# A change to a kernel

A Trainium2 kernel in raw Bass for eight cores. Each change is traced through the code before it is run; then its result is given, and at the end why.

## The inputs

From the reference program:

~~~python
D_MODEL = 1024
BATCH = 1
SEQ = 1024
DEPTH = 1
CHUNK = 64
Q_BLOCK = 128
HEAD_DIM = 64
N_SB_HEADS = 8
N_FOX_HEADS = 8
SB_WIDTH = N_SB_HEADS * HEAD_DIM
FOX_WIDTH = N_FOX_HEADS * HEAD_DIM
N_BRANCHES = 2
D_FF = 2816
CONV_WIDTH = 3
EPS = 1e-6
OFF_SB = 0
OFF_FOX = OFF_SB + 3 * SB_WIDTH
OFF_FORGET = OFF_FOX + 3 * FOX_WIDTH
OFF_GATE = OFF_FORGET + N_FOX_HEADS
IN_COLS = OFF_GATE + N_BRANCHES * D_MODEL
kernel_name = "hybrid_stickbreak_fox_convffn"
_drawn_inputs = setup_inputs
def setup_inputs(seed: int = 0) -> dict:
    key = jax.random.key(seed)
    ks = jax.random.split(key, 16)
    nrm = lambda k, shape, fan_in: jax.random.normal(k, shape, jnp.float32) * fan_in ** -0.5
    gain = lambda k, shape: 1.0 + 0.1 * jax.random.normal(k, shape, jnp.float32)
    return {
        "x": jax.random.normal(ks[0], (BATCH, SEQ, D_MODEL), jnp.float32),
        "g_mix": gain(ks[1], (DEPTH, D_MODEL)),
        "w_in": nrm(ks[2], (DEPTH, D_MODEL, IN_COLS), D_MODEL),
        "b_forget": jax.random.uniform(ks[3], (DEPTH, N_FOX_HEADS), jnp.float32, 1.0, 5.0),
        "b_gate": 0.01 * jax.random.normal(ks[4], (DEPTH, N_BRANCHES * D_MODEL), jnp.float32),
        "g_q": gain(ks[5], (DEPTH, HEAD_DIM)),
        "g_k": gain(ks[6], (DEPTH, HEAD_DIM)),
        "w_o_sb": nrm(ks[7], (DEPTH, SB_WIDTH, D_MODEL), SB_WIDTH),
        "w_o_fox": nrm(ks[8], (DEPTH, FOX_WIDTH, D_MODEL), FOX_WIDTH),
        "w_out": nrm(ks[9], (DEPTH, D_MODEL, D_MODEL), D_MODEL),
        "g_ffn": gain(ks[10], (DEPTH, D_MODEL)),
        "w_up": nrm(ks[11], (DEPTH, D_MODEL, 2 * D_FF), D_MODEL),
        "conv_w": nrm(ks[12], (DEPTH, CONV_WIDTH, 2 * D_FF), CONV_WIDTH),
        "conv_b": 0.01 * jax.random.normal(ks[13], (DEPTH, 2 * D_FF), jnp.float32),
        "w_down": nrm(ks[14], (DEPTH, D_FF, D_MODEL), D_FF),
    }
def setup_inputs(seed=0):
    import zlib
    import numpy as np
    out = dict(_drawn_inputs(seed))
    spreads = {}
    factors = {'b_gate': 25.936, 'g_q': 3.476, 'g_k': 3.37, 'conv_b': 8.0}
    for name, (base, spread) in spreads.items():
        noise = np.random.default_rng([zlib.crc32(name.encode()), seed]).standard_normal(out[name].shape)
        drawn = base * np.exp(spread * noise) if base else spread * noise
        out[name] = __import__('jax').numpy.asarray(drawn.astype(out[name].dtype))
    for name, factor in factors.items():
        out[name] = (out[name] * factor).astype(out[name].dtype)
    return out
~~~

## The kernel

This version passes the check below. Parts that the changes do not touch are left out, as marked.

~~~python
from contextlib import ExitStack
import concourse.bass as bass
from concourse import mybir
F32 = mybir.dt.float32
F32R = mybir.dt.float32r
ALU = mybir.AluOpType
ACT = mybir.ActivationFunctionType
NCORES = 8
P = 128
S = 1024
D = 1024
H = 8
# ... lines 13 to 16 left out
KT = D // P
TB = S // P
# ... lines 19 to 21 left out
T = P + HALO
OWN0 = S - T
PAIRS = H // 2
# ... lines 25 to 27 left out
SB, FX = 0, 1
# ... lines 29 to 38 left out
ORDER = [("v", SB, i) for i in range(4)]
ORDER += [("q", SB, p) for p in range(PAIRS - 1)]
for _p in range(PAIRS):
    ORDER += [("k", _p), ("q", FX, _p)] + [("q", SB, PAIRS - 1)] * (_p == 0)
ORDER += [("k", PAIRS)]
ORDER += [("v", FX, i) for i in range(4)]
for _p in range(3):
    ORDER += [("k", PAIRS + 1 + _p)] + [("gate", 3 * _p + j) for j in range(3)]
ORDER += [("gate", m) for m in range(9, 2 * KT)]
ORDER += [("branch", m) for m in range(KT)] + [("out", m) for m in range(KT)]
for _f in range(FT + DOWN_LAG):
    if _f < FT:
        ORDER += [("up", 0, _f), ("up", 1, _f)]
    if _f >= DOWN_LAG:
        ORDER += [("down", _f - DOWN_LAG)]
NW = len(ORDER)
WIDX = {key: w for w, key in enumerate(ORDER)}
Q_AT = {key[1:]: n for n, key in enumerate(key for key in ORDER if key[0] == "q")}
Q_GROUPS = [(SB, 0, PAIRS - 1), (SB, PAIRS - 1, PAIRS), (FX, 0, PAIRS)]
GATE_BANK = [0, 0, 1] * 3 + [m % 2 for m in range(2 * KT - 9)]
ITEMS = []
for _i in range(4):
    ITEMS += [("x", 2 * _i), ("w", _i), ("x", 2 * _i + 1)]
ITEMS += [("w", w) for w in range(4, NW)]
ITEM_OF_W = {n: i for i, (kind, n) in enumerate(ITEMS) if kind == "w"}
ITEM_OF_X = {n: i for i, (kind, n) in enumerate(ITEMS) if kind == "x"}
def whole(w):
    return ORDER[w][0] in ("q", "gate", "branch", "out", "up")
SPLIT = [w for w in range(NW) if not whole(w)]
FIRST_DOWN = SPLIT.index(WIDX["down", 0])
def slot_of(w):
    if whole(w):
        return None
    n = SPLIT.index(w)
    if n >= FIRST_DOWN:
        late = (n - FIRST_DOWN) % (KT + RING)
        return ("ring", (FIRST_DOWN + late - RING - 2) % RING) if late < RING else ("x", late - RING)
    if RING <= n < RING + 2:
        return ("keys", n - RING)
    return ("ring", n if n < RING else (n - RING - 2) % RING)
PREV = [max([u for u in range(w) if slot_of(u) and slot_of(u) == slot_of(w)], default=None) for w in range(NW)]
LATE_ITEM = [ITEM_OF_W[WIDX["out", RAWS]], ITEM_OF_W[WIDX["up", 0, 0]] + RAWS + 1]
LOAN_ITEM, LOAN_END = ITEM_OF_W[WIDX["v", FX, 0]], ITEM_OF_W[WIDX["gate", 14]]
RAW, _free = [], list(range(RAWS))
for _i in range(len(ITEMS)):
    if _i == LOAN_ITEM:
        LOAN = _free.pop(0)
    if _i == LOAN_END:
        _free.insert(0, LOAN)
    if _i in LATE_ITEM:
        _free.insert(0, RAWS + LATE_ITEM.index(_i))
    RAW.append(_free.pop(0))
    _free.append(RAW[-1])
RAW_PREV = [max([j for j in range(i) if RAW[j] == RAW[i]], default=None) for i in range(len(ITEMS))]
LOAN_PREV = max(j for j in range(LOAN_ITEM) if RAW[j] == LOAN)
RAW_FILLS = [sum(RAW[j] == RAW[i] for j in range(i + 1)) for i in range(len(ITEMS))]
def splitter(i):
# ... lines 96 to 102 stand in the diff
LOW_COUNT = [sum(splitter(j) == splitter(i) for j in range(i + 1)) for i in range(len(ITEMS))]
def unit_index(a):
    return a if a < SB_HALO else a - 1
def build(nc, xt, wall, cols_in, mats_in, hmask_in, pad_in, out):
    cum_dram = nc.dram_tensor("neg_cum_forget", (H, S), F32, kind="Internal").ap()
    with ExitStack() as ctx:
        def sb(name, shape, dt=F32):
            return ctx.enter_context(nc.sbuf_tensor(name, shape, dt))
        def ps(name):
            return ctx.enter_context(nc.psum_tensor(name, [P, 2 * HALF], F32))
        def sem(name):
            return ctx.enter_context(nc.semaphore(name))
        raw = [sb(f"raw{j}", [P, W])[:] for j in range(RAWS)]
        ring_h = [sb(f"ring_h{j}", [P, W], F32R) for j in range(RING)]
        ring_l = [sb(f"ring_l{j}", [P, W], F32R) for j in range(RING)]
        x_scaled = sb("own_x_scaled", [P, KT, T])
        xhl = sb("x_split", [P, KT, 2, S], F32R)
        v_t = sb("v_split", [P, TB * H * 2 * HD], F32R)
        v = v_t[:].rearrange("p (t h s d) -> p t h s d", t=TB, h=H, s=2)
        kk = sb("k_split", [P, 4, S], F32R)
        prob_t = sb("prob", [P, 3 * S])
        prob_buf = [prob_t[:, S * j:S * j + S] for j in range(3)]
        pt_t = sb("prob_turned", [P, 2 * KT * T], F32R)
        pt = pt_t[:, 0:4 * HALF].rearrange("p (f k s t) -> p f k s t", f=2, k=4, s=2)
        q_t = sb("q_split", [P, 2 * KT * T], F32R)
        qhl = q_t[:].rearrange("p (m e s t) -> p m e s t", m=PAIRS, e=2, s=2)
        wf = pt_t[:, 0:5 * KT * H].rearrange("p (k r h) -> p k r h", k=KT, r=5)
        pth = sb("halo_prob_turned", [P, TB, 2, HALO * H], F32R)
        rms_t = sb("token_scale", [P, KT * T])
        rms = rms_t[:, 0:S]
        stage_t = sb("stage", [P, KT * T])
        stage = [stage_t[:, HALF * c:HALF * c + HALF] for c in range(2)]
        o_t = sb("attn_out", [P, KT * T])
        o_full = o_t[:].rearrange("p (k t) -> p k t", k=KT)
        cum_t = sb("cum", [P, KT * T])
        cum = cum_t[:, 0:S]
        qf_t = sb("q_full", [P, PAIRS * T])
        qf = qf_t[:].rearrange("p (m t) -> p m t", m=PAIRS)
        norm = sb("norm", [P, PAIRS * T])
        otmp = sb("otmp", [P, 2 * P])
        otmp_h = sb("otmp_halo", [P, PAIRS, 2 * HALO])
        halo_q = sb("halo_queries", [P, 2, HALO_AT + P], F32R)
        rown = sb("own_scale", [P, T])
        cols = sb("cols", [P, NCOLS])
        mats = sb("mats", [P, 2, P])
# ... lines 148 to 156 left out
        gates_by = [t.rearrange("p (m b t) -> p m b t", m=n, b=2)[:, j] for t, n in (
            (prob_t[:, 3 * S - 6 * T:3 * S], 3), (qf_t[:], 2), (rms_t[:, 0:6 * T], 3)) for j in range(n)]
# ... lines 159 to 162 left out
        cum_halo = stage_t[0:2 * H, 0:S]
# ... lines 164 to 166 left out
        x_own = prob_t[:, 0:KT * T].rearrange("p (k t) -> p k t", k=KT)
# ... lines 168 to 180 left out
        halo_low = [prob_t[:, 2 * S:2 * S + HALF], norm[:, 0:HALF]]
        halo_z = [cum_t[0:2 * H, 0:S], sc[FX_HALO % 2][0:2 * H, :]]
        v_bank = [pjb[0], pjb[1], sc[0][:, 0:HALF], sc[0][:, HALF:], sc[1][:, 0:HALF], sc[1][:, HALF:], tp, pjb[0]]
        q_bank = {SB: [sc[1][:, 0:HALF], sc[1][:, HALF:], tp, pjb[1]], FX: [pjb[0]] * PAIRS}
# ... lines 185 to 195 left out
        own_scaled, q_scaled, q_high, q_low = (sem(n) for n in ("own_scaled", "q_scaled", "q_high", "q_low"))
# ... lines 197 to 208 left out
        hp_turned, hp_high, hp_low, hpv_done, hq_act, hq_dve, hq_picked, h_half, h_osum, h_odone = (sem(n) for n in (
            "hp_turned", "hp_high", "hp_low", "hpv_done", "hq_act", "hq_dve", "hq_picked", "h_half", "h_osum", "h_odone"))
        g_scaled, g_sig = sem("g_scaled"), sem("g_sig")
        y_mul, y_add = sem("y_mul"), sem("y_add")
        x_own_in, x2_done, x2_sq, ss_added, ss2, r2_ln, r2_done = (sem(n) for n in (
            "x_own_in", "x2_done", "x2_sq", "ss_added", "ss2", "r2_ln", "r2_done"))
# ... lines 215 to 218 left out
        def parts(w):
            kind, j = slot_of(w)
            if kind == "ring":
                return ring_h[j][:], ring_l[j][:]
            if kind == "keys":
# ... lines 224 to 227 left out
        def split_ready(eng, w):
            eng.wait_ge(*low_done(ITEM_OF_W[w]))
# ... lines 230 to 233 left out
        def norm_bank(p):
            return turn_bank[0] if p == PAIRS else pjb
        def heads_of(p):
            a = 2 * p if p < PAIRS else 2 * p + 1
            return a, a + 1
        def scores_of(a):
            return halo_z[(SB_HALO, FX_HALO).index(a)] if a in (SB_HALO, FX_HALO) else sc[a % 2][:]
        def halo_picked():
            return tp[:, 0:H * 33].rearrange("p (m e x) -> p m e x", e=2, x=33)[:, :, :, 0:32:8]
        def branch_of(a):
            return SB if a <= SB_HALO else FX
        def k_slot(a):
            u = unit_index(a)
            return 2 * (u // 2 % 2) + u % 2
        def k_split_at(a, c):
            u = unit_index(a)
            return 4 * (u // 2) + 2 * c + u % 2 + 1
        def rows_of(a):
            lo, hi = slice(0, HD), slice(HD, P)
            return (lo, hi) if unit_index(a) % 2 == 0 else (hi, lo)
        block = ctx.enter_context(nc.Block())
        @block.sync
        def _(sp):
            def load(i):
                j = RAW_PREV[i]
                if j is not None:
                    if splitter(j):
                        sp.wait_ge(*low_done(j))
                    else:
                        sp.wait_ge(w_used, ITEMS[j][1] + 1)
                    if ITEMS[j][0] == "x":
                        sp.wait_ge(squared, ITEMS[j][1] + 1)
                elif i >= RAWS:
                    sp.wait_ge(w_used, WIDX["out", 0] if RAW[i] == RAWS else WIDX["up", 0, 0])
                if i == LOAN_END:
                    sp.wait_ge(score_free, SB_HALO + H)
                kind, n = ITEMS[i]
                sp.dma_start(raw[RAW[i]], xt[n] if kind == "x" else wall[n]).then_inc(raw_in[RAW[i]], 16)
            sp.dma_start(cols[:], cols_in).then_inc(cols_sem, 16)
            for i in range(3):
                load(i)
            sp.dma_start(mats[:], mats_in[:, 0:2, :]).then_inc(mats_sem, 16)
            sp.dma_start(stage_t[:, 0:2 * P].rearrange("p (a b) -> p a b", a=2), mats_in[:, 2:4, :]).then_inc(masks_sem, 16)
            sp.dma_start(hmask[:], hmask_in).then_inc(masks_sem, 16)
            sp.dma_start(o_t[0:H, 0:S], pad_in).then_inc(pad_sem, 16)
            for i in range(3, len(ITEMS)):
# ... lines 280 to 288 stand in the diff
            sp.wait_ge(stored[1], 16)
        @block.gpsimd
        def _(pool):
            pool.memset(ones[:], 1.0).then_inc(ones_set, 1)
            pool.memset(halo_q[:].bitcast(F32), 0.0).then_inc(halo_q_set, 1)
            pool.wait_ge(mats_sem, 16)
            pool.tensor_copy(identr[:], ident).then_inc(const_r, 1)
            pool.wait_ge(masks_sem, 32)
            pool.tensor_copy(maskr[:], stage_t[:, 0:2 * P].rearrange("p (a b) -> p a b", a=2)).then_inc(const_r, 1)
            def halo_queries(p):
                pool.wait_ge(q_low, 3 if p >= PAIRS else 2 if p == PAIRS - 1 else 1)
                if p:
                    pool.wait_ge(halo_scored, p)
                else:
                    pool.wait_ge(halo_q_set, 1)
                for e in range(2):
                    at = halo_q[:, e, HALO_AT:HALO_AT + 64].rearrange("p (s k n) -> p s k n", s=2, n=8)[:, :, 0:HALO, 0]
                    o = pool.tensor_copy(at, qhl[:, p % PAIRS, e, :, 0:HALO].bitcast(F32))
                o.then_inc(halo_q_in, 1)
# ... lines 308 to 321 stand in the diff
                i = ITEM_OF_W[w]
                pe.wait_ge(raw_in[RAW[i]], 16 * RAW_FILLS[i])
                for kt in kts:
                    if ready:
                        ready(kt)
                    mm = pe.matmul(o[:, 0:T], raw[RAW[i]][:, kt * P:(kt + 1) * P], moving[:, kt, :], start=kt == first, stop=kt == last)
                return mm
            def v_step(o, t, kt, hi, lo, start, stop):
                xh, xl = (xhl[:, kt, s, t * P:(t + 1) * P] for s in range(2))
                pe.matmul(o, xh, hi, start=start, stop=False)
                pe.matmul(o, xh, lo, start=False, stop=False)
                return pe.matmul(o, xl, hi, start=False, stop=stop)
            def v_sb(t, kts):
                for kt in kts:
                    hi, lo = (a[:, HALF * (kt % 2):HALF * (kt % 2) + HALF] for a in parts(kt // 2))
                    mm = v_step(v_bank[t], t, kt, hi, lo, kt == 0, kt == KT - 1)
                    if t == TB - 1 and kt % 2 == 1:
                        mm.then_inc(w_used, 1)
                return mm
            def forget(o, c):
                for kt in range(KT):
                    for part in range(2):
                        mm = pe.matmul(o[0:5 * H, :], wf[:, kt, :, :], xhl[:, kt, part, HALF * c:HALF * c + HALF],
                                       start=kt == 0 and part == 0, stop=kt == KT - 1 and part == 1)
                mm.then_inc(forget_done, 1)
            def queries(br, p):
                w = WIDX["q", br, p]
                pe.wait_ge(own_scaled, KT)
                plain(q_bank[br][p], w, range(KT), x_scaled).then_inc(w_used, 1)
            def keys(p, c, kts):
                w = WIDX["k", p]
                split_ready(pe, w)
                hi, lo = (t.rearrange("p (k n) -> p k n", k=KT) for t in parts(w))
                for kt in kts:
                    xh, xl = (xhl[:, kt, s, HALF * c:HALF * c + HALF] for s in range(2))
                    pe.matmul(pjb[c], hi[:, kt, :], xh, start=kt == 0, stop=False)
                    pe.matmul(pjb[c], hi[:, kt, :], xl, start=False, stop=False)
                    mm = pe.matmul(pjb[c], lo[:, kt, :], xh, start=False, stop=kt == KT - 1)
                if kts[-1] == KT - 1:
                    mm.then_inc((k_half, w_used)[c], 1)
            def keys_norm(p, c):
                pe.wait_ge(k_sq, 2 * (p - PAIRS) + c + 1)
                if p == PAIRS:
                    pe.wait_ge(pt_high, 2 * H - 2)
                    pe.wait_ge(pt_low, 2 * H - 2)
                pe.matmul(norm_bank(p)[c], head_ones, norm[:, 0:HALF], start=True, stop=True).then_inc(k_norm, 1)
# ... lines 368 to 373 left out
            def score(a):
                u, br = unit_index(a), branch_of(a)
                group = 3 if br == FX else 2 if u == 2 * PAIRS - 2 or u == 2 * PAIRS - 1 else 1
# ... lines 377 to 390 left out
                pe.matmul(o[:, S - P:S], identr[:], maskr[:, br, :], start=False, stop=True).then_inc(scored, 1)
# ... lines 392 to 444 left out
            def halo_pick(br):
# ... lines 446 to 450 left out
                mm.then_inc(hq_picked, 1)
            def v_fx(n, kts=range(KT)):
                hh, t = divmod(n, TB)
                w = WIDX["v", FX, 2 * hh]
# ... lines 455 to 472 left out
            def gate(m):
                w = WIDX["gate", m]
                if m < 9 and m % 3 != 1:
                    pe.wait_ge(k_ln, 2 * (m // 3 + 1) + 1 + GATE_BANK[m])
                else:
                    pe.wait_ge(g_scaled, max(n for n in range(m) if GATE_BANK[n] == GATE_BANK[m]) + 1)
                plain(pjb[GATE_BANK[m]], w, range(KT), x_scaled).then_inc(w_used, 1)
            pe.wait_ge(ones_set, 1)
            for n in range(WARM):
                pe.matmul(pv[:, 0:P], ones[:], ones[:], start=True, stop=True)
            pe.wait_ge(w_high, 2)
            for part in range(3):
                if part == 1:
                    pe.wait_ge(*low_done(ITEM_OF_X[0]))
                elif part == 2:
                    split_ready(pe, 0)
                for t in range(6):
                    pe.matmul(v_bank[t], xhl[:, 0, part % 2, t * P:(t + 1) * P], parts(0)[part // 2][:, 0:HALF], start=part == 0, stop=False)
            for kt in range(1, KT):
                pe.wait_ge(*low_done(ITEM_OF_X[kt]))
                split_ready(pe, kt // 2)
                for t in range(6):
                    mm = v_sb(t, [kt])
                    if kt == KT - 1:
                        mm.then_inc(v_done, 1)
            pe.wait_ge(sq_added, KT - 1)
            pe.wait_ge(ones_set, 1)
            for t in range(TB):
                mm = pe.matmul(pv[:, t:t + 1], prob_buf[2][:, t * P:(t + 1) * P], ones[:, 0:1], start=True, stop=True)
            mm.then_inc(col_summed, 1)
            v_sb(6, range(KT)).then_inc(v_done, 1)
            pe.wait_ge(wf_low, 1)
            pe.wait_ge(col_ln, 1)
            forget(pv, 0)
            pe.wait_ge(v_low, 1)
            v_sb(7, range(KT))
            pe.wait_ge(v_low, 4)
            for c in range(2):
                mm = pe.matmul(sc[0][:, HALF * c:HALF * c + HALF], ones[:], prob_buf[2][:, HALF * c:HALF * c + HALF], start=True, stop=True)
            mm.then_inc(row_summed, 1)
            forget(pjb[1], 1)
            for p in range(PAIRS - 1):
                pe.wait_ge(v_low, 5 + p)
                queries(SB, p)
            pe.wait_ge(const_r, 2)
            for p in range(PAIRS):
# ... lines 519 to 527 stand in the diff
                else:
                    pe.wait_ge(k_staged, 2 * p)
                    pe.wait_ge(q_scaled, Q_AT[SB, PAIRS - 1] + 1)
                keys(p, 1, range(6))
                if p:
                    turn(a)
                keys(p, 1, range(6, KT))
                pe.wait_ge(k_staged, 2 * p + 1)
                queries(FX, p)
                if p:
                    values(a)
                    turn(b)
                if p == 0:
                    pe.wait_ge(k_staged, 2)
                    queries(SB, PAIRS - 1)
                for n, u in enumerate(heads_of(p)):
# ... lines 544 to 554 stand in the diff
            keys(PAIRS, 1, range(6, KT))
            queries_norm()
            v_fx(0)
            values(a)
            turn(b)
            v_fx(1)
            values(b)
            v_fx(2)
            halo_weigh(SB)
            keys_norm(PAIRS, 0)
            v_fx(3)
            halo_values(SB)
            keys_norm(PAIRS, 1)
            v_fx(4)
            halo_pick(SB)
            for n in range(5, TB):
                v_fx(n)
            pe.wait_ge(v_low, TB + 6)
            score_pair(PAIRS)
            for n in range(TB, 2 * TB):
                v_fx(n)
            for p in range(PAIRS + 1, 2 * PAIRS):
                a, b = heads_of(p - 1)
                g = 3 * (p - PAIRS - 1)
                if p == PAIRS + 1:
                    pe.wait_ge(v_low, 3 * TB - 1)
                else:
                    pe.wait_ge(g_scaled, g - 1)
                keys(p, 0, range(KT))
                turn(a)
                if p == PAIRS + 1:
                    pe.wait_ge(v_low, 3 * TB)
                else:
                    pe.wait_ge(g_scaled, g)
                keys(p, 1, range(4))
                keys_norm(p, 0)
                keys(p, 1, range(4, 6))
                values(a)
                keys(p, 1, range(6, KT))
                turn(b)
                gate(g)
                keys_norm(p, 1)
                gate(g + 1)
                values(b)
                gate(g + 2)
                score_pair(p)
            a, b = heads_of(2 * PAIRS - 1)
            gate(9)
            gate(10)
            turn(a)
            gate(11)
            values(a)
            turn(b)
            gate(12)
            values(b)
            gate(13)
            gate(14)
            halo_weigh(FX)
            gate(15)
            halo_values(FX)
            def branch(m, br):
                w = WIDX["branch", m]
# ... lines 617 to 627 left out
            branch(0, SB)
            halo_pick(FX)
            for m in range(1, 3):
                branch(m, SB)
            for m in range(KT):
                if m >= 3:
                    branch(m, SB)
                branch(m, FX).then_inc(w_used, 1)
            def output(m, kts):
                w = WIDX["out", m]
# ... lines 638 to 654 left out
            def up(f, kts=range(KT)):
                for c in range(2):
                    w = WIDX["up", c, f]
# ... lines 658 to 668 left out
            def down(f):
                w = WIDX["down", f]
# ... lines 671 to 695 left out
        def _(act):
            high_at = [0]
            def square(i):
                w = ITEMS[i][1]
                act.activation(x_scaled[:, w, :], raw[RAW[i]][:, OWN0:S], ACT.Copy, scale=cols[:, CG_MIX + w:CG_MIX + w + 1]).then_inc(own_scaled, 1)
# ... lines 701 to 703 left out
            def high_to(n):
                for i in range(high_at[0], n):
# ... lines 706 to 710 left out
                    kind, w = ITEMS[i]
                    t = raw[RAW[i]]
                    if kind == "x":
                        act.activation(xhl[:, w, 0, :], t, ACT.Copy, scale=cols[:, CG_MIX + w:CG_MIX + w + 1]).then_inc(w_high, 1)
                    else:
                        if PREV[w] is not None:
                            act.wait_ge(w_used, PREV[w] + 1)
                        elif slot_of(w)[0] == "x":
                            act.wait_ge(w_used, WIDX["branch", 0])
# ... lines 720 to 723 left out
            def high_through(*key):
                high_to(ITEM_OF_W[WIDX[key]] + 1)
            def v_out(br, n):
# ... lines 727 to 737 left out
                else:
                    act.wait_ge(w_used, WIDX["v", FX, 2 * hh] + 2)
# ... lines 740 to 742 left out
            def q_out(group):
                br, first, end = Q_GROUPS[group]
                if br == SB:
                    act.wait_ge(q_scaled, Q_AT[SB, end - 1] + 1)
# ... lines 747 to 753 left out
            def k_out(p, c):
                if p < PAIRS:
                    act.wait_ge(k_staged, 2 * p + c + 1)
                else:
                    act.wait_ge(k_normed, 2 * (p - PAIRS) + c + 1)
                if p >= 2:
                    act.wait_ge(halo_scored, p - 1)
                for a in heads_of(p):
                    r = rows_of(a)[0]
                    act.activation(kk[r, k_slot(a), HALF * c:HALF * c + HALF], stage[c][r, :], ACT.Copy).then_inc(k_high, 1)
# ... lines 764 to 795 left out
            def load_cum(x):
                act.wait_ge(cum_stored, 16)
                if x < H:
# ... lines 799 to 804 left out
                    act.dma_start(cum_buf[x % 2], cum_dram[x:x + 1, :].to_broadcast([P, S])).then_inc(cum_in[x % 2], 16)
# ... lines 806 to 824 left out
            def half_sum(a):
                u = unit_index(a)
                own, other = rows_of(a)
                act.wait_ge(pv_used, 2 * u + 2)
                if u >= 2:
                    act.wait_ge(o_done, u - 1)
                act.activation(otmp[own, :], values_bank[u % 2][other, :], ACT.Copy).then_inc(half_out, 1)
# ... lines 832 to 847 left out
            def halo_out(br):
                act.wait_ge(hq_picked, br + 1)
# ... lines 850 to 872 left out
            high_through("k", 0)
# ... lines 874 to 885 left out
            k_out(0, 0)
            high_through("k", 1)
            k_out(0, 1)
            for p in range(1, PAIRS):
# ... lines 890 to 892 left out
                if p > 1:
                    half_sum(a - 1)
# ... lines 895 to 897 left out
                k_out(p, 0)
                high_through("k", p + 1)
                turn_out(a)
                sb_end(b)
                k_out(p, 1)
                half_sum(a)
# ... lines 904 to 909 left out
            half_sum(a - 1)
            halo_lows(SB)
            act.wait_ge(q_scaled, 2 * PAIRS)
            act.activation(norm[:], qf_t[:], ACT.Square).then_inc(q_sq, 1)
            sb_exp(b)
            sb_ln(b)
            sb_end(a)
            high_through("v", FX, 1)
            sb_exp(SB_HALO)
            turn_out(a)
            sb_ln(SB_HALO)
            sb_end(b)
            act.wait_ge(q_norm, 1)
            act.activation(norm[:, 0:2 * T], tp[:, 0:2 * T], ACT.Ln, scale=1.0 / HD, bias=eps)
            act.activation(norm[:, 2 * T:4 * T], pv[:, 0:2 * T], ACT.Ln, scale=1.0 / HD, bias=eps).then_inc(q_ln, 1)
            act.wait_ge(q_ln, 1)
            act.activation(norm[:], norm[:], ACT.Exp, scale=-0.5).then_inc(q_inv, 1)
            half_sum(a)
            turn_out(b)
            high_through("v", FX, 2)
            sb_end(SB_HALO)
            half_sum(b)
            k_square(PAIRS, 0)
            halo_weights(SB)
            k_inverse(PAIRS, 0)
            q_out(2)
            load_cum(0)
            load_cum(1)
            k_out(PAIRS, 0)
            k_square(PAIRS, 1)
            halo_copy(SB)
            k_inverse(PAIRS, 1)
            k_out(PAIRS, 1)
            for n in range(2 * TB):
                if n == 2:
                    halo_out(SB)
                if n in (10, 13):
                    fx_weights(heads_of(PAIRS)[n // 13])
                v_out(FX, n)
                if n in (5, 8):
                    high_through(*(("v", FX, 3), ("k", PAIRS + 1))[n // 8])
            for p in range(PAIRS + 1, 2 * PAIRS):
                a, b = heads_of(p - 1)
                if p > PAIRS + 1:
                    fx_weights(a)
                if p > PAIRS + 1:
                    fx_weights(b)
                k_square(p, 0)
                turn_out(a)
# ... lines 959 to 971 stand in the diff
            fx_weights(b)
            turn_out(a)
# ... lines 974 to 982 stand in the diff
                act.activation(gates[m], gates[m], ACT.Sigmoid, bias=cols[:, n:n + 1]).then_inc(g_sig, 1)
            halo_weights(FX)
            for m in range(6):
                sigmoid(m)
            halo_copy(FX)
# ... lines 988 to 993 stand in the diff
            def channels_out(m):
                act.wait_ge(x2_done, m + 1)
                act.activation(h2[:, m, :], x2[:, m, :], ACT.Copy, scale=cols[:, CG_FFN + m:CG_FFN + m + 1]).then_inc(h2_done, 1)
                if m >= 2:
                    act.wait_ge(ss_added, max(m - 2, 1))
                act.activation(sq2[m % 2], x2[:, m, :], ACT.Square).then_inc(x2_sq, 1)
            for m in range(KT):
                channels_out(m)
            act.wait_ge(ss2, 1)
            act.activation(r2, out_bank[0][:, 0:T], ACT.Ln, scale=1.0 / D, bias=eps).then_inc(r2_ln, 1)
            act.wait_ge(r2_ln, 1)
            act.activation(r2, r2, ACT.Exp, scale=-0.5).then_inc(r2_done, 1)
            def conv_start(f):
                act.wait_ge(u_normed, f + 1)
                if f >= 2:
                    act.wait_ge(a_full, f - 1)
                for c in range(2):
                    n = c * FT + f
                    act.activation(u_conv_t[f % 2][:, c, :], u_full[f % 2][:, c, HALO:T], ACT.Identity,
                                   scale=cols[:, C_TAP[2] + n:C_TAP[2] + n + 1], bias=cols[:, C_CONV_B + n:C_CONV_B + n + 1]).then_inc(u_tap2, 1)
            def silu(f):
                act.wait_ge(u_conv, 2 * f + 1)
                act.activation(u_conv_t[f % 2][:, 0, :], u_conv_t[f % 2][:, 0, :], ACT.Silu).then_inc(u_silu, 1)
            def act_out(f):
                act.wait_ge(a_full, f + 1)
                act.activation(act_t[:, f, 0, :], act_full[f % 2], ACT.Copy).then_inc(a_high, 1)
            def tail_items(f):
                return min(ITEM_OF_W[WIDX["up", 1, f]] + TAIL_LEAD, len(ITEMS))
            for f in range(FT):
                if f:
                    if f == 1:
                        act.preload_act_table_set("silu_and_others")
                    silu(f - 1)
                conv_start(f)
                if f:
                    act_out(f - 1)
                high_to(tail_items(f))
            silu(FT - 1)
            act_out(FT - 1)
            high_to(len(ITEMS))
            act.wait_ge(half_done, 1)
            act.activation(out_t[:, 0:HALF], tv[:, 0:HALF], ACT.Copy).then_inc(out_copied[0], 1)
            act.wait_ge(out_copied[0], 1)
            act.dma_start(out[:, 0:HALF], out_t[:, 0:HALF]).then_inc(stored[0], 16)
            act.wait_ge(stored[0], 16)
        @block.vector
        def _(dve):
            low_at = [0]
            def low_to(n):
                for i in range(low_at[0], n):
                    if splitter(i) != "vector":
                        continue
                    kind, w = ITEMS[i]
                    t = raw[RAW[i]]
                    dve.wait_ge(w_high, HIGH_COUNT[i])
                    if kind == "x":
# ... lines 1050 to 1055 left out
            def low_through(*key):
                low_to(ITEM_OF_W[WIDX[key]] + 1)
            def v_out(br, n):
# ... lines 1059 to 1061 left out
                dve.wait_ge(v_high, n + 1 + (TB if br == FX else 0))
                dve.scalar_tensor_tensor(out=v[:, t, h, 1, :], in0=src.rearrange("p (h d) -> p h d", d=HD), scalar=rcol[:, t:t + 1],
                                         in1=v[:, t, h, 0, :].bitcast(F32), op0=ALU.mult, op1=ALU.subtract).then_inc(v_low, 1)
            def q_full(br, p):
                dve.wait_ge(w_used, WIDX["q", br, p] + 1)
                if br == FX:
                    dve.wait_ge(q_low, 1 if p < PAIRS - 1 else 2)
                dve.scalar_tensor_tensor(out=qf[:, p, :], in0=q_bank[br][p][:, 0:T], scalar=HD ** -0.5 if br == SB else 1.0, in1=rown[:],
                                         op0=ALU.mult, op1=ALU.mult).then_inc(q_scaled, 1)
# ... lines 1071 to 1078 left out
            def k_full(p, c):
                if c:
                    dve.wait_ge(w_used, WIDX["k", p] + 1)
# ... lines 1082 to 1089 left out
            def k_out(p, c):
                for a in heads_of(p):
                    own, other = rows_of(a)
                    half = slice(HALF * c, HALF * c + HALF)
                    dve.wait_ge(k_high, k_split_at(a, c))
                    dve.tensor_tensor(kk[other, k_slot(a), half], stage[c][own, :], kk[own, k_slot(a), half].bitcast(F32),
                                      ALU.subtract).then_inc(k_low, 1)
# ... lines 1097 to 1152 left out
            def halo_mask(br):
                s = halo_z[br][:, OWN0:S]
# ... lines 1155 to 1162 left out
            def halo_copy(br):
                dve.wait_ge(hpv_done, 2 * br + 2)
                dve.tensor_copy(prob((SB_HALO, FX_HALO)[br])[0:4 * H, HALF:S], pv[0:4 * H, :]).then_inc(hq_dve, 1)
# ... lines 1166 to 1172 left out
            def gate(m):
                dve.wait_ge(w_used, WIDX["gate", m] + 1)
                if m == 0:
                    dve.wait_ge(hq_picked, 1)
                dve.tensor_tensor(gates[m], pjb[GATE_BANK[m]][:, 0:T], rown[:], ALU.mult).then_inc(g_scaled, 1)
# ... lines 1178 to 1197 left out
            dve.tensor_copy(rown[:], rms[:, OWN0:S]).then_inc(own_scale, 1)
            dve.wait_ge(own_scale, 1)
            low_through("k", 0)
# ... lines 1201 to 1213 left out
            k_out(0, 0)
            k_full(0, 1)
            k_out(0, 1)
            q_full(FX, 0)
# ... lines 1218 to 1223 left out
            dve.tensor_tensor(cum[0:H, :], cum[0:H, :], o_t[0:H, 0:S], ALU.add).then_inc(f_dve, 1)
            for p in range(1, PAIRS):
# ... lines 1226 to 1229 left out
                    head_out(a - 1)
                k_full(p, 0)
                sb_sum(b)
                sb_log(b)
                turn_out(a)
                k_full(p, 1)
                k_out(p, 0)
                k_out(p, 1)
                q_full(FX, p)
                head_out(a)
                turn_out(b)
                if p == 1:
                    q_out(1)
            a, b = heads_of(PAIRS - 1)
            sb_sum(a)
            sb_log(a)
            head_out(a - 1)
            halo_sum(SB)
            halo_mask(SB)
            k_full(PAIRS, 0)
            sb_sum(b)
            sb_log(b)
            turn_out(a)
            k_full(PAIRS, 1)
            sb_sum(SB_HALO)
            head_out(a)
            turn_out(b)
            sb_log(SB_HALO)
            dve.wait_ge(q_inv, 1)
            dve.wait_ge(gq_set, 1)
            dve.scalar_tensor_tensor(out=qf_t[:], in0=qf_t[:], scalar=gqs, in1=norm[:], op0=ALU.mult, op1=ALU.mult).then_inc(q_normed, 1)
            head_out(b)
            halo_weights(SB)
            k_normal(PAIRS, 0)
            q_out(2)
            k_out(PAIRS, 0)
            halo_copy(SB)
            k_normal(PAIRS, 1)
            k_out(PAIRS, 1)
            a, b = heads_of(PAIRS)
            for n in range(2 * TB):
                if n == 2:
                    halo_out(SB)
                if n in (9, 12):
                    fx_bias((a, b)[n // 12])
# ... lines 1275 to 1282 stand in the diff
                if p > PAIRS + 1:
                    fx_bias(a)
                    fx_bias(b)
                    fx_weights(a)
                    fx_weights(b)
                k_full(p, 0)
                turn_out(a)
                k_normal(p, 0)
                k_out(p, 0)
                k_full(p, 1)
                head_out(a)
                turn_out(b, [0])
# ... lines 1295 to 1303 stand in the diff
            fx_bias(b)
            fx_weights(a)
            gate(9)
            fx_weights(b)
            turn_out(a)
            gate(10)
            halo_sum(FX)
            halo_mask(FX)
            head_out(a)
# ... lines 1313 to 1320 stand in the diff
            gate(14)
            gate(15)
            halo_copy(FX)
            halo_out(FX)
            for m in range(KT):
                t = y_tmp[m % 4]
                dve.wait_ge(w_used, WIDX["branch", m] + 1)
                dve.wait_ge(g_sig, 2 * m + 2)
                dve.tensor_tensor(t, trio[m % 3][:, :, 0:T], gates_by[m], ALU.mult).then_inc(y_mul, 1)
                dve.wait_ge(y_mul, m + 1)
                dve.tensor_tensor(mix[:, m, :], t[:, 0, :], t[:, 1, :], ALU.add).then_inc(y_add, 1)
            dve.wait_ge(x_own_in, 16)
            def square_sum(m):
                dve.wait_ge(x2_sq, m + 1)
                if m:
                    if m > 1:
                        dve.wait_ge(ss_added, m - 1)
                    dve.tensor_tensor(sq2[2], sq2[2] if m > 1 else sq2[0], sq2[m % 2], ALU.add).then_inc(ss_added, 1)
            for m in range(KT):
                dve.wait_ge(w_used, WIDX["out", m] + 1)
                dve.tensor_tensor(x2[:, m, :], out_bank[m % 6][:, 0:T], x_own[:, m, :], ALU.add).then_inc(x2_done, 1)
                if m:
                    square_sum(m - 1)
            square_sum(KT - 1)
            def act_product(f):
                u = u_conv_t[f % 2]
                dve.wait_ge(u_silu, f + 1)
                dve.wait_ge(u_conv, 2 * f + 2)
                if f >= 2:
                    dve.wait_ge(a_low, f - 1)
                dve.tensor_tensor(act_full[f % 2], u[:, 0, :], u[:, 1, :], ALU.mult).then_inc(a_full, 1)
            def act_low(f):
                dve.wait_ge(a_high, f + 1)
                dve.tensor_tensor(act_t[:, f, 1, :], act_full[f % 2], act_t[:, f, 0, :].bitcast(F32), ALU.subtract).then_inc(a_low, 1)
            def tail_items(f):
                return min(ITEM_OF_W[WIDX["up", 1, f]] + TAIL_LEAD, len(ITEMS))
            for f in range(FT):
                s, u = u_full[f % 2], u_conv_t[f % 2]
                dve.wait_ge(w_used, WIDX["up", 1, f] + 1)
                dve.wait_ge(r2_done, 1)
                dve.tensor_tensor(s, trio[f % 3][:, :, 0:T], r2.unsqueeze(1).broadcast_to([P, 2, T]), ALU.mult).then_inc(u_normed, 1)
                if f:
                    act_product(f - 1)
                for c in range(2):
                    n = c * FT + f
                    dve.wait_ge(u_tap2, 2 * f + c + 1)
# ... lines 1367 to 1379 left out
def kernel(x, g_mix, w_in, b_forget, b_gate, g_q, g_k, w_o_sb, w_o_fox, w_out, g_ffn, w_up, conv_w, conv_b, w_down):
# ... lines 1381 to 1394 left out
    for n, key in enumerate(ORDER):
# ... lines 1396 to 1405 left out
        elif key[0] == "gate":
            wall[n] = columns(win, off_gate + P * (KT * (key[1] % 2) + key[1] // 2))
        elif key[0] == "branch":
# ... lines 1409 to 1435 left out
    def given(name, shape):
        return nc.dram_tensor(name, shape, F32, kind="ExternalInput").ap()
    out = nc.dram_tensor("out", (P, D), F32, kind="ExternalOutput").ap()
    build(nc, given("in_xt", (KT, P, S)), given("in_wall", (NW, P, W)), given("in_cols", (P, NCOLS)), given("in_mats", (P, 4, P)),
          given("in_hmask", (2 * H, 2, T)), given("in_pad", (H, S)), out)
    x_t = a["x"][0].T
    in_maps = []
    for c in range(NCORES):
        n = P * (c + 1)
        xt = np.zeros((D, S), np.float32)
        xt[:, S - n:] = x_t[:, 0:n]
        pad = np.zeros((H, S), np.float32)
        pad[:, 0:S - n] = NEG
        in_maps.append({"in_xt": xt.reshape(KT, P, S), "in_wall": wall, "in_cols": cols, "in_mats": mats, "in_hmask": hmask, "in_pad": pad})
    r = run_bass_kernel_spmd(nc, in_maps, core_ids=list(range(NCORES)))
    return np.concatenate([r.results[c]["out"] for c in range(NCORES)], axis=0).reshape(1, S, D)
~~~

## The check

Each version is built for the chip and then run in the instruction-level simulator with its race detector on. The run must end, and the outputs must be finite and agree with the reference within bounds. A version can fail by a data race, a semaphore race, a deadlock, NaN or inf, wrong values, a read of memory that it has not written, or a refusal by the build. The simulator fills memory that was never written with NaN and refuses most reads of bytes that still belong to an earlier tile. The race detector takes semaphore waits and drains, with what follows from them, as order. Queue order serves between TensorE's matmuls and transposes, except in the row-tile case below; on another engine it does not order a compute instruction's write after an earlier compute instruction's read, whatever the distance. It also counts as data races, when nothing orders them, two engines on one PSUM bank and 32-partition quadrant, reads included; two matmuls from different row tiles of one tiling mode into one bank and quadrant; and two Pool instructions in which different Q7 cores both read or both write the same 16 partitions, the cores being counted from each operand's start partition. A wait on an engine's compute instruction covers its earlier compute instructions. Most reads of SBUF or PSUM bytes last written under another tensor's name are refused, padding included.

## Change 1, to the kernel above

~~~diff
--- before.py
+++ after.py
@@ -96,7 +96,7 @@
     kind, n = ITEMS[i]
     if kind == "w" and whole(n):
         return None
-    if kind == "x" or n < 4 or n >= WIDX["branch", 0] or ORDER[n] in (("k", 0), ("v", FX, 3)):
+    if kind == "x" or n < 4 or n >= WIDX["branch", 0] or ORDER[n][0:2] == ("k", 0) or n > WIDX["v", FX, 2]:
         return "vector"
     return "pool"
 HIGH_COUNT = [sum(splitter(j) is not None for j in range(i + 1)) for i in range(len(ITEMS))]
@@ -280,9 +280,6 @@
                 if i == ITEM_OF_W[WIDX["k", 2]]:
                     sp.wait_ge(f_dve, 3)
                     sp.dma_start(cum_dram[:, :], cum[0:H, :]).then_inc(cum_stored, 16)
-                if i == ITEM_OF_W[WIDX["out", 1]]:
-                    sp.wait_ge(hq_picked, 2)
-                    sp.dma_start(x_own, xt[:, :, OWN0:S].rearrange("k p t -> p k t")).then_inc(x_own_in, 16)
                 load(i)
             sp.wait_ge(out_copied[1], 1)
             sp.dma_start(out[:, HALF:D], out_t[:, HALF:D]).then_inc(stored[1], 16)
@@ -308,14 +305,14 @@
             for i, (kind, w) in enumerate(ITEMS):
                 if splitter(i) == "pool":
                     hi, lo = parts(w)
-                    if ORDER[w][0] == "k" and ORDER[w][1] > PAIRS:
-                        halo_queries(ORDER[w][1] - 1)
                     pool.wait_ge(w_high, HIGH_COUNT[i])
                     pool.tensor_tensor(lo, raw[RAW[i]], hi.bitcast(F32), ALU.subtract).then_inc(low_g, 1)
                     if ORDER[w][0] == "k" and ORDER[w][1] < PAIRS:
                         halo_queries(ORDER[w][1] - 1)
-                    if ORDER[w] in (("k", PAIRS - 1), ("k", 2 * PAIRS - 1)):
-                        halo_queries(ORDER[w][1])
+                    if ORDER[w] == ("k", PAIRS - 1):
+                        halo_queries(PAIRS - 1)
+            for p in range(PAIRS, 2 * PAIRS):
+                halo_queries(p)
         @block.tensor
         def _(pe):
             def plain(o, w, kts, moving, ready=None, first=0, last=KT - 1):
@@ -519,9 +516,12 @@
                 a, b = heads_of(p - 1)
                 if p == 0:
                     pe.wait_ge(v_low, TB)
-                else:
-                    pe.wait_ge(q_scaled, Q_AT[FX, p - 1] + 1)
-                keys(p, 0, range(KT))
+                if p < 2:
+                    if p:
+                        pe.wait_ge(q_scaled, Q_AT[FX, 0] + 1)
+                    keys(p, 0, range(KT))
+                else:
+                    keys(p, 0, range(1, KT))
                 if p == 0:
                     pe.wait_ge(f_summed, 2)
                     pe.wait_ge(row_ln, 1)
@@ -544,11 +544,12 @@
                     score(u)
                     if p and not n:
                         score_halo(p - 1)
+                        pe.wait_ge(q_scaled, Q_AT[FX, p] + 1)
+                        keys(p + 1, 0, range(1))
                         values(b)
             score_halo(PAIRS - 1)
             a, b = heads_of(PAIRS - 1)
-            pe.wait_ge(q_scaled, 2 * PAIRS)
-            keys(PAIRS, 0, range(KT))
+            keys(PAIRS, 0, range(1, KT))
             pe.wait_ge(k_staged, 2 * PAIRS)
             keys(PAIRS, 1, range(6))
             turn(a)
@@ -959,13 +960,13 @@
                 k_inverse(p, 0)
                 k_out(p, 0)
                 half_sum(a)
+                if p + 1 < 2 * PAIRS:
+                    high_through("k", p + 1)
                 k_square(p, 1)
                 turn_out(b)
                 k_inverse(p, 1)
+                k_out(p, 1)
                 half_sum(b)
-                k_out(p, 1)
-                if p + 1 < 2 * PAIRS:
-                    high_through("k", p + 1)
             a, b = heads_of(2 * PAIRS - 1)
             load_cum(H)
             fx_weights(a)
@@ -974,9 +975,9 @@
             halo_lows(FX)
             half_sum(a)
             turn_out(b)
+            half_sum(b)
             fx_weights(FX_HALO)
             act.preload_act_table_set("sigmoid_and_others")
-            half_sum(b)
             def sigmoid(m):
                 n = CB_GATE + KT * (m % 2) + m // 2
                 act.wait_ge(g_scaled, m + 1)
@@ -988,6 +989,7 @@
             for m in range(6, 12):
                 sigmoid(m)
             halo_out(FX)
+            act.dma_start(x_own, xt[:, :, OWN0:S].rearrange("k p t -> p k t")).then_inc(x_own_in, 16)
             for m in range(12, 2 * KT):
                 sigmoid(m)
             act.preload_act_table_set("natural_log_exp_and_others")
@@ -1275,8 +1277,8 @@
                 if n in (11, 14):
                     fx_weights((a, b)[n // 14])
                 v_out(FX, n)
-                if n == 5:
-                    low_through("v", FX, 3)
+                if n in (5, 10):
+                    low_through(*(("v", FX, 3), ("k", PAIRS + 1))[n // 10])
             for p in range(PAIRS + 1, 2 * PAIRS):
                 a, b = heads_of(p - 1)
                 g = 3 * (p - PAIRS - 1)
@@ -1295,9 +1297,11 @@
                 gate(g)
                 turn_out(b, [1])
                 k_normal(p, 1)
+                k_out(p, 1)
                 gate(g + 1)
-                k_out(p, 1)
                 head_out(b)
+                if p + 1 < 2 * PAIRS:
+                    low_through("k", p + 1)
                 gate(g + 2)
             a, b = heads_of(2 * PAIRS - 1)
             fx_bias(a)
@@ -1313,8 +1317,8 @@
             turn_out(b)
             gate(11)
             fx_bias(FX_HALO)
+            gate(12)
             head_out(b)
-            gate(12)
             fx_weights(FX_HALO)
             gate(13)
             halo_weights(FX)
~~~

### Trace

1. The diff, in order.
 - `splitter`: `v FX 3` (still) and now k5, k6, k7 return "vector"; k1 to k4 and v FX 0 to 2 stay "pool". This moves `LOW_COUNT` and `low_done`.
 - sync: the `x_own` DMA is removed with its `hq_picked, 2` wait.
 - gpsimd: `halo_queries(4..7)` go after the split loop.
 - tensor: `keys(p+1, 0, range(1))` is issued early into `pjb[0]`, and the rest later as `range(1, KT)`; the `q_scaled` waits move.
 - scalar: the high split of k(p+1) moves before `k_square(p, 1)`; `k_out(p, 1)` goes before `half_sum(b)`; the last `half_sum(b)` goes before `fx_weights(FX_HALO)`; the `x_own` DMA follows `halo_out(FX)`.
 - vector: low splits of k5 at n=10 and of k6 and k7 in the pair loop; `k_out(p, 1)` before `gate(g+1)`; `gate(12)` before `head_out(b)`.

2. Splitter. `ORDER[n][0:2] == ("k", 0)` matches only k0. `n > WIDX["v", FX, 2]` takes v FX 3, k5 to k7, branches and downs; gates, outs and ups return None earlier by `whole`. `HIGH_COUNT` counts non-None items, so it is unchanged. `low_to` goes through items in ITEMS order, so the Vector count rises in order. The body of `low_done` is left out, but `LOW_COUNT` is formed per splitter.

3. Split pieces on Vector. `lo` is written after `dve.wait_ge(w_high, HIGH_COUNT[i])`; Scalar raised that after `w_used, PREV[w] + 1`, so the previous readers of the ring slot have finished. An earlier Pool write to the slot precedes the PE read through `split_ready`. The order closes.

4. Pool. Old calls: `halo_queries(4)`, (5), (6) before the low pieces of k5, k6, k7, then (7). New: 4, 5, 6, 7, the same set. Each waits `q_low, 3` and `halo_scored, p`, so `halo_q` is rewritten only after pair p-1 is scored. Does anything now wait for Pool in a ring? The last Pool split is v FX 2, whose high piece Scalar makes before `k_square(PAIRS, 0)`; then Pool is free. No cycle.

5. Early keys, accumulation. For p=1: `score_halo(0)`, wait `q_scaled` 6 (Q order SB0, SB1, SB2, FX0, SB3, FX1, FX2, FX3, so Q_AT[FX,1]=5), then k-tile 0 with `start=True` into `pjb[0]`. At p=2 come tiles 1 to 7. Trips: k2 at p=1, k3 at p=2 (wait 7), k4 at p=3 (wait 8, equal to the removed `2 * PAIRS`). At p=0 nothing is started, and p=1 does all 8 tiles behind wait 4. `kts[-1]` is 0 in the early call, so `k_half` is not raised early.

6. Does another group write `pjb[0]` in between? Between stand `values(b)`, the second `score(u)` and, at the end, `score_halo(PAIRS - 1)`. In the earlier version all three stood directly before `keys(p+1, 0)` with only a `q_scaled` wait, so an output of theirs in `pjb[0]` would have been destroyed before its evacuation. Scores go to `sc`. The Trainium skill says `first_mm` clears one bank only, so other banks leave this group alone. FX queries used `pjb[0]`, and the wait covers their read by Vector.

7. Can the early wait for the k split lock? At p=3 it needs k4: Pool does k3, `halo_queries(2)` (halo_scored 2), `halo_queries(3)` (halo_scored 3), then k4. `score_halo(2)` gives 3 just before the new wait. Scalar makes the k4 high piece before `turn_out(a)` in trip 3, and `score` needs the later `k_out(p, 1)`. For k2, Pool needs only `halo_queries(0)`, which has no scored wait; k3 needs halo_scored 1. No cycle. `q_full(FX, p)` on Vector stands before `head_out(a)` and does not need `values(b)`.

8. k5 low at n=10. Scalar makes the high piece at n=8. Vector has finished `fx_bias` for n=9 and its `v_out` 10, so Scalar is not waiting for Vector there. Its `fx_weights` at n=11 comes later as before. Closed.

9. Scalar waits for k6 before `k_square(5, 1)`. Its raw slot could depend on a gate. Items are k5, g0, g1, g2, k6; with one slot on loan the rotation is RAWS-1, and RAWS is left out. With rotation 4 or more the predecessor is k5 or earlier, already split. With 3 it is g0: `gate(0)` waits `k_ln, 3`, raised by `k_inverse(5, 0)`, before the wait, and stands before `keys_norm(p, 1)`. With 2 it would be g1, behind `keys_norm`, and lock; nothing printed shows so small a rotation. k7 in trip 6 repeats this with g3 and `k_ln` 5. The k6 low piece on Vector comes at the end of trip 5 after `head_out(b)`, and needs nothing from trip 6.

10. Pair loop order. Vector `k_out(p, 1)` waits `k_high` from Scalar `k_out(p, 1)`, which waits `k_normed` from `k_normal(p, 1)`, just before. Scalar's `k_inverse` needs `keys_norm(p, 1)`, behind `gate(g)`, not `gate(g+1)`. `half_sum(b)`, which needs `values(b)`, now comes after, so Vector no longer waits for it there. `gate(g+1)` on PE needs `g_scaled` g+1, raised by `gate(g)` before. kk slot reuse keeps its `halo_scored, p - 1` wait.

11. Tail. PE: gate(12) (bank 1, needs g_scaled 11 from gate 10), `values(b)`, gate(13). Vector's `gate(12)` precedes `head_out(b)`; PE's gate(12) precedes `values(b)`. Scalar's `half_sum(b)` needs `values(b)`, whose turned halves come from `turn_out(b)` on both engines, earlier. `fx_bias(FX_HALO)` does not wait for the halo exponent. No ring.

12. `x_own` DMA. It writes `prob_t[:, 0:KT * T]`, and `halo_out(FX)` begins with `act.wait_ge(hq_picked, br + 1)`, that is 2, the removed wait's value. The gates in `prob_t` start at `3 * S - 6 * T`, well above. The increment is 16 and the only printed wait, on Vector, is 16. A plain copy from the Activation queue is legal by the Trainium skill. SP's late raw loads keep their own `w_used` waits, and `w_used` at `WIDX["out", 0]` follows the pick in PE order.

13. Weighing. No certain fault is found. The riskiest new access is the split `pjb[0]` group, closed by `pe.wait_ge(q_scaled, Q_AT[FX, p] + 1)` and by no other `pjb[0]` writer in between; the remaining doubt is a lock over a raw slot of unseen count. The forecast is a pass.

Verdict before the run: it passes the check (chance of passing: 83 in 100).

### Result

The version passed the check. It also gave the right result on a Trainium2 chip.

## Why change 1 passed

A near version deadlocked:

~~~text
DeadlockException: Deadlock detected!
simulate(): machine quiescent with 52 timeline(s) still parked — deadlock:
  core 0 I-130: parked on SemWait { wait: SyncWait { sync_type: semaphore, id: 109, ant_name: Some("low_v"), wait_mode: sem_ge_imm, wait_value: Some(15), wait_reg: None }, receive_overhead_ns: 0 }
  core 0 I-1845: parked on SemWait { wait: SyncWait { sync_type: semaphore, id: 109, ant_name: Some("low_v"), wait_mode: sem_ge_imm, wait_value: Some(15), wait_reg: None }, receive_overhead_ns: 29 }
~~~

From that version to this one:

~~~diff
--- before.py
+++ after.py
@@ -1278,6 +1278,6 @@
                     fx_weights((a, b)[n // 14])
                 v_out(FX, n)
-                if n == 5:
-                    low_through("v", FX, 3)
+                if n in (5, 10):
+                    low_through(*(("v", FX, 3), ("k", PAIRS + 1))[n // 10])
             for p in range(PAIRS + 1, 2 * PAIRS):
                 a, b = heads_of(p - 1)
~~~

The change makes Vector the splitter of k5, through `n > WIDX["v", FX, 2]`. PE then starts trip 5 with `keys(p, 0, range(KT))`, which opens with `split_ready`. Vector's own trip 5 starts with `k_full(p, 0)`, which takes the result of those keys (its wait for half 0 is left out, but the `k_full(p, 1)` of the same trip shows `dve.wait_ge(w_used, WIDX["k", p] + 1)`, a count that the second half of those keys raises). The low piece of k5 must therefore be made before that trip. `low_through(*(("v", FX, 3), ("k", PAIRS + 1))[n // 10])` at n = 10 does this. Scalar's high piece already stands at n = 8, and Vector's `v_out` 10 waits for a later Scalar increment, so nothing blocks it there.

The near version differs only in those two lines, making v FX 3 alone at n = 5. Vector would then reach k5 only in `low_through("k", p + 1)`, after `head_out(b)` at the end of trip 5.

Its message fits. Vector's splits count eight x, four SB values (12), k0 (13), v FX 3 (14), k5 (15), and both printed instructions wait for `low_v` at 15. Likely one is PE's `split_ready` and the other a sync load whose raw slot held k5; the message names neither engine. The rule comes from the code: in-order queues with a wait closing a ring.

The raced simulation and the chip run both passed.

The trace in hindsight. The forecast was right. Step 8 decided it, but only half: it showed that the new split does not block Scalar, and did not ask what happens if k5 is split later, the ring that the near version met. Step 13 named the split `pjb[0]` group as riskiest instead. Step 2 is false in one place: `whole` names "branch" too, so the branches return None with the gates, outs and ups, and the new condition takes only v FX 3, k5 to k7 and the downs; the verdict does not turn on it. The `q_scaled` waits 6, 7 and 8, the gate waits `k_ln` 3 and 5, and gate 12's wait for 11 recount correctly. Step 9 rested on the unprinted RAWS, step 11 on the left-out body of `fx_bias`, and step 6 on an inference about left-out bank lines. The result settles the raw-slot doubt of steps 9 and 13.

To carry over. When a split moves to another engine, count its semaphore value and find where that engine's queue makes the piece; it must stand before the first instruction there that waits for work consuming the piece.
